# A change to a kernel

A Trainium2 kernel in Tile. Each change is traced through the code before it is run; then its result is given, and at the end why.

## The inputs

From the reference program:

~~~python
D_MODEL = 1024
BATCH = 1
SEQ = 512
DEPTH = 1
CTX_LEN = 256
GRID_W = 64
D_FF = 2816
N_MOD = 9
EPS = 1e-6
GDN_HEADS = D_MODEL // 128
GDN_HEAD_DIM = 128
GDN_WIDTH = GDN_HEADS * GDN_HEAD_DIM
CONV_K = 5
CHUNK = 64
POOL_WINDOWS = (2, 4, 8, 16)
POOL_GROUPS = len(POOL_WINDOWS)
POOL_WIDTH = D_MODEL // 2
POOL_GROUP_DIM = POOL_WIDTH // POOL_GROUPS
N_BRANCH = 2
QKV_END = 3 * GDN_WIDTH
AB_END = QKV_END + 4 * GDN_HEADS
GATE_END = AB_END + GDN_WIDTH
POOL_END = GATE_END + POOL_WIDTH
MIX_IN = POOL_END + N_BRANCH * D_MODEL
kernel_name = "hybrid_pool_gdn_macaron_dit"
_drawn_inputs = setup_inputs
def setup_inputs(seed: int = 0) -> dict:
    key = jax.random.key(seed)
    ks = jax.random.split(key, 24)
    f32 = jnp.float32
    def nrm(k, shape, fan_in):
        return jax.random.normal(k, shape, f32) * fan_in ** -0.5
    def gain(k, shape):
        return 1.0 + 0.02 * jax.random.normal(k, shape, f32)
    dt = jnp.exp(jax.random.uniform(ks[12], (DEPTH, 2, GDN_HEADS), f32, np.log(1e-3), np.log(1e-1)))
    return {
        "x": jax.random.normal(ks[0], (BATCH, SEQ, D_MODEL), f32),
        "c": jax.random.normal(ks[1], (BATCH, D_MODEL), f32),
        "ctx": jax.random.normal(ks[2], (BATCH, CTX_LEN, D_MODEL), f32),
        "c_ctx": jax.random.normal(ks[3], (D_MODEL,), f32),
        "w_ada": nrm(ks[4], (DEPTH, D_MODEL, N_MOD * D_MODEL), D_MODEL),
        "b_ada": 0.02 * jax.random.normal(ks[5], (DEPTH, N_MOD * D_MODEL), f32),
        "norm1_w": gain(ks[6], (DEPTH, D_MODEL)),
        "ffn1_w_in": nrm(ks[7], (DEPTH, D_MODEL, 2 * D_FF), D_MODEL),
        "ffn1_w_out": nrm(ks[8], (DEPTH, D_FF, D_MODEL), D_FF),
        "norm2_w": gain(ks[9], (DEPTH, D_MODEL)),
        "w_mix_in": nrm(ks[10], (DEPTH, D_MODEL, MIX_IN), D_MODEL),
        "conv_w": nrm(ks[11], (DEPTH, CONV_K, QKV_END), CONV_K),
        "a_log": jnp.log(jax.random.uniform(ks[13], (DEPTH, 2, GDN_HEADS), f32, 1.0, 16.0)),
        "dt_bias": dt + jnp.log(-jnp.expm1(-dt)),
        "gdn_norm_w": gain(ks[14], (DEPTH, GDN_HEAD_DIM)),
        "w_gdn_proj": nrm(ks[15], (DEPTH, GDN_WIDTH, D_MODEL), GDN_WIDTH),
        "pool_w": nrm(ks[16], (DEPTH, POOL_GROUPS, POOL_GROUP_DIM, POOL_GROUP_DIM), POOL_GROUP_DIM),
        "pool_scale": gain(ks[17], (DEPTH, POOL_WIDTH)),
        "w_pool_proj": nrm(ks[18], (DEPTH, POOL_WIDTH, D_MODEL), POOL_WIDTH),
        "w_mix_out": nrm(ks[19], (DEPTH, D_MODEL, D_MODEL), D_MODEL),
        "norm3_w": gain(ks[20], (DEPTH, D_MODEL)),
        "ffn2_w_in": nrm(ks[21], (DEPTH, D_MODEL, 2 * D_FF), D_MODEL),
        "ffn2_w_out": nrm(ks[22], (DEPTH, D_FF, D_MODEL), D_FF),
        "final_norm_w": gain(ks[23], (D_MODEL,)),
    }
def setup_inputs(seed=0):
    import zlib
    import numpy as np
    out = dict(_drawn_inputs(seed))
    spreads = {}
    factors = {'ctx': 4.516,
     'c_ctx': 4.424,
     'norm1_w': 6.365,
     'norm2_w': 5.582,
     'gdn_norm_w': 36.563,
     'pool_scale': 28.397,
     'norm3_w': 30.754,
     'final_norm_w': 8.107}
    for name, (base, spread) in spreads.items():
        noise = np.random.default_rng([zlib.crc32(name.encode()), seed]).standard_normal(out[name].shape)
        drawn = base * np.exp(spread * noise) if base else spread * noise
        out[name] = __import__('jax').numpy.asarray(drawn.astype(out[name].dtype))
    for name, factor in factors.items():
        out[name] = (out[name] * factor).astype(out[name].dtype)
    return out
~~~

## The kernel

This version passes the check below. Parts that the changes do not touch are left out, as marked.

~~~python
from contextlib import ExitStack
import numpy as np
import concourse.bass as bass
import concourse.tile as tile
from concourse import mybir
from concourse._compat import with_exitstack
F32 = mybir.dt.float32
F32R = mybir.dt.float32r
AF = mybir.ActivationFunctionType
ALU = mybir.AluOpType
AX = mybir.AxisListType
PSUM = bass.MemoryType.PSUM
DRAM = bass.MemoryType.DRAM
D = 1024
KT = 8
LAT = 512
CTX = 256
T = LAT + CTX
FF = 2816
NF = FF // 128
NP = NF // 2
EPS = 1e-6
QB = 8
AHEAD = 2
PAIRED = (0, 4, 1, 5, 2, 6, 3, 7)
G2 = ((0, 3), (3, 7), (7, 11))
WB = 4
H = 8
PARTS = {"lat": (0, LAT), "ctx": (LAT, CTX)}
BOTH = ("lat", "ctx")
ONLY = ("lat",)
R_BADA, R_N1, R_N2, R_N3, R_NF, R_PS, R_GN = 0, 72, 80, 88, 96, 104, 108
CHUNKS = ((4, 5, 0, 1, 2, 3), (5, 4, 3, 2, 1, 0))
C_TF, C_TB, C_SF, C_SB, C_CF, C_CB = range(6)
@with_exitstack
def layer_kernel(ctx, tc, a, out):
    nc = tc.nc
    act, dve, pool, pe, sp = nc.scalar, nc.vector, nc.gpsimd, nc.tensor, nc.sync
    base = ctx.enter_context(tc.tile_pool(name="base", bufs=1, reuse_waits="tile"))
    wp = ctx.enter_context(tc.tile_pool(name="wp", bufs=1, reuse_waits="tile"))
    ps = ctx.enter_context(tc.tile_pool(name="ps", bufs=8, space=PSUM))
    dr = ctx.enter_context(tc.tile_pool(name="dr", bufs=1, space=DRAM))
    def bank(tag="b"):
        return ps.tile([128, 512], F32, tag=tag, name=tag, bufs={"b": 4, "g": 2, "a": 2}[tag])
    turn = [0]
    def next_bank():
        turn[0] = (turn[0] + 1) % 4
        return bank("bgba"[turn[0]])
    xs_cm = tc.tile_pool(name="xs", bufs=1, reuse_waits="tile")
    xs = xs_cm.__enter__()
    hp_cm = tc.tile_pool(name="hp", bufs=1, side="right", reuse_waits="tile")
    hp = hp_cm.__enter__()
    hhi = hp.tile([128, KT, T], F32R, tag="hhi", name="hhi")
    hlo = hp.tile([128, KT, T], F32R, tag="hlo", name="hlo")
    bp_cm = tc.tile_pool(name="b12", bufs=1, side="right", reuse_waits="tile")
    bp = bp_cm.__enter__()
    cvec = bp.tile([16, 128], F32, name="cvec")
    sp.dma_start(out=cvec[0:8], in_=a["c"])
    sp.dma_start(out=cvec[8:16], in_=a["c_ctx"])
    ident = base.tile([128, 128], F32, name="ident")
    act.dma_start(out=ident, in_=a["consts"][0])
    xin_cm = tc.tile_pool(name="xin", bufs=1, reuse_waits="tile")
    xin = xin_cm.__enter__()
    tok = [xin.tile([128, D], F32, name=f"tok{i}") for i in range(6)]
    ssq = xs.tile([128, 6], F32, name="ssq")
    for i in range(6):
        src = a["x"][i * 128:(i + 1) * 128] if i < 4 else a["ctx"][(i - 4) * 128:(i - 3) * 128]
        sp.dma_start(out=tok[i], in_=src)
    ones = base.tile([128, 128], F32, name="ones")
    pool.memset(ones, 1.0)
    mhalf = base.tile([128, 32], F32, name="mhalf")
    pool.memset(mhalf, -0.5)
    sc = xs.tile([128, KT, 32], F32, name="sc")
    pool.memset(sc, 0.0)
    vb = bank("a")
    pe.transpose(vb[:, 0:16], cvec, ident[0:16, 0:16])
    for s in range(2):
        act.activation(out=sc[:, :, s], in_=vb[:, 8 * s:8 * s + 8], func=AF.Silu)
    rows = bp.tile([128, 2, 128], F32, name="rows")
    pool.memset(rows, 0.0)
    for r0, n, key in ((R_BADA, 72, "b_ada"), (R_N1, 8, "norm1_w"),
                       (R_N2, 8, "norm2_w"), (R_N3, 8, "norm3_w"), (R_NF, 8, "final_norm_w"),
                       (R_PS, 4, "pool_scale"), (R_GN, 1, "gdn_norm_w")):
        act.dma_start(out=rows[r0:r0 + n, 0, :], in_=a[key])
    act.dma_start(out=rows[0:120, 1, :], in_=a["conv_w"])
    vec = base.tile([128, 2, 128], F32, name="vec")
    vb = bank("a")
    pe.transpose(vb[:, 0:128], rows[:, 0, :], ident)
    pe.transpose(vb[:, 128:256], rows[:, 1, :], ident)
    dve.tensor_copy(out=vec.rearrange("p a b -> p (a b)"), in_=vb[:, 0:256])
    mods = base.tile([128, 72, 2], F32, name="mods")
    eff = base.tile([128, 4, KT, 2], F32, name="eff")
    def weights(src, k0, nk, c0, engs=(act, dve)):
        stg = wp.tile([128, KT, 128], F32, tag="stg", name="stg", bufs=2)
        sp.dma_start(out=stg[:, :nk], in_=src[k0 * 128:(k0 + nk) * 128, c0:c0 + 128].rearrange("(k p) m -> p k m", p=128))
        parts = [halves(stg[:, i:min(i + 4, nk)], *engs) for i in range(0, nk, 4)]
        return [(lambda k, e=e: parts[k // 4][e][:, k % 4]) for e in range(2)]
    def halves(w, first=act, second=dve):
        n = w.shape[1]
        hi = wp.tile([128, 4, 128], F32R, tag="whi", name="whi", bufs=WB)
        lo = wp.tile([128, 4, 128], F32R, tag="wlo", name="wlo", bufs=WB)
        (first.copy if first is act else first.tensor_copy)(out=hi[:, :n], in_=w)
        second.tensor_tensor(out=lo[:, :n], in0=w, in1=hi[:, :n], op=ALU.subtract)
        return hi[:, :n], lo[:, :n]
    def job(w, act_hi, act_lo, ks, parts, new=None):
        res = {p: (new or bank)() for p in parts}
        whi, wlo = w
        n = len(ks)
        for i, k in enumerate(ks):
            for j, (ww, hh) in enumerate(((whi, act_hi), (whi, act_lo), (wlo, act_hi))):
                for p in parts:
                    o, m = PARTS[p]
                    pe.matmul(res[p][:, :m], lhsT=ww(i), rhs=hh(k)[:, o:o + m],
                              start=(i == 0 and j == 0), stop=(i == n - 1 and j == 2))
        return res
    def ada(cts, tags="bb", room=None):
        for _ in ada_steps(cts, tags, room):
            pass
    def ada_steps(cts, tags="bb", room=None):
        b = bank(tags[0])
        for e, t in enumerate(cts):
            pl_, tag, bufs = room or (wp, "stg", 2)
            stg = pl_.tile([128, KT, 128], F32, tag=tag, name=tag, bufs=bufs)
            sp.dma_start(out=stg, in_=a["w_ada"][:, t * 128:(t + 1) * 128].rearrange("(k p) m -> p k m", p=128))
            for i in range(2):
                for j in range(4):
                    k = 2 * j + i
                    pe.matmul(b[32 * j:32 * j + 32, e * 128:(e + 1) * 128], lhsT=sc[:, k, :], rhs=stg[:, k, :],
                              start=(i == 0), stop=(i == 1))
        s = xs.tile([128, 256], F32, tag="ada", name="ada", bufs=1)
        dve.tensor_copy(out=s, in_=b[:, :256])
        yield
        b2 = bank(tags[1])
        for i in range(2):
            pe.transpose(b2[:, i * 128:(i + 1) * 128], s[:, i * 128:(i + 1) * 128], ident)
        r = xs.tile([128, 2, 2], F32, tag="adar", name="adar", bufs=2)
        dve.tensor_reduce(out=r, in_=b2[:, :256].rearrange("p (t j s) -> p t s j", t=2, j=4)[:, :, :2, :],
                          axis=AX.X, op=ALU.add)
        for i, t in enumerate(cts):
            dve.tensor_scalar(out=mods[:, t, :], in0=r[:, i, :], scalar1=vec[:, 0, R_BADA + t:R_BADA + t + 1],
                              scalar2=None, op0=ALU.add)
    def mod_scale(n, k, mod, rn):
        dve.tensor_scalar(out=eff[:, n, k, :], in0=mods[:, mod * 8 + k, :], scalar1=1.0,
                          scalar2=vec[:, 0, rn + k:rn + k + 1], op0=ALU.add, op1=ALU.mult)
    def mod_gate(n, mod, half):
        dve.tensor_scalar(out=eff[:, n], in0=mods[:, mod * 8:mod * 8 + 8, :], scalar1=0.5 if half else 1.0,
                          scalar2=None, op0=ALU.mult)
    def rstd_of(ssq, n, dim):
        v = wp.tile([128, 32], F32, tag="rs", name="rs", bufs=4)
        dve.tensor_scalar(out=v[:, :n], in0=ssq, scalar1=1.0 / dim, scalar2=EPS, op0=ALU.mult, op1=ALU.add)
        r = wp.tile([128, 32], F32, tag="rs", name="rs", bufs=4)
        pool.tensor_tensor(out=r[:, :n], in0=v[:, :n], in1=mhalf[:, :n], op=ALU.pow)
        return r
    def order(first, then):
        tc.add_manual_dep(then.ins, first.ins.name,
                          mybir.DependencyInfo(mybir.DependencyClass.NoSync, mybir.DependencyReason.DATA),
                          reason="the flags of the bank")
    def split_act(src, hi, lo):
        act.copy(out=hi, in_=src)
        dve.tensor_tensor(out=lo, in0=src, in1=hi, op=ALU.subtract)
    def norm_acc(tmp, acc, src, k, n, tag="sq", bufs=2):
        if k == 0:
            act.activation(out=acc[:, :n], in_=src, func=AF.Square)
        else:
            sq = tmp.tile([128, n], F32, tag=tag, name="sq", bufs=bufs)
            act.activation(out=sq, in_=src, func=AF.Square)
            dve.tensor_tensor(out=acc[:, :n], in0=acc[:, :n], in1=sq, op=ALU.add)
    def rstd_rows(tmp, acc, parts, ssq=None, tag="b", dtag=("diag", 1)):
        n = sum(PARTS[p][1] for p in parts)
        if ssq is None:
            ssq = bank(tag)
            for i in range(n // 128):
                pe.matmul(ssq[:, i:i + 1], lhsT=acc[:, i * 128:(i + 1) * 128], rhs=ones[:, 0:1])
        r = rstd_of(ssq[:, :n // 128], n // 128, D)
        diag = tmp.tile([128, n], F32, tag=dtag[0], name="diag", bufs=dtag[1])
        for i in range(n // 128):
            dve.tensor_scalar(out=diag[:, i * 128:(i + 1) * 128], in0=ident, scalar1=r[:, i:i + 1],
                              scalar2=None, op0=ALU.mult)
        bs, o = {}, 0
        for p in parts:
            m = PARTS[p][1]
            bs[p] = bank(tag)
            pe.matmul(bs[p][:, :m], lhsT=ones, rhs=diag[:, o:o + m])
            o += m
        return bs
    def modulated(tmp, rb, src, k, en, shift, parts, tag="nt", bufs=2, eng=dve):
        n = sum(PARTS[p][1] for p in parts)
        t = tmp.tile([128, n], F32, tag=tag, name="nt", bufs=bufs)
        for s, p in enumerate(parts):
            o, m = PARTS[p]
            eng.tensor_tensor(out=t[:, o:o + m], in0=src[:, o:o + m], in1=rb[p][:, :m], op=ALU.mult)
            act.activation(out=t[:, o:o + m], in_=t[:, o:o + m], func=AF.Identity, scale=eff[:, en, k, s:s + 1],
                           bias=mods[:, shift * 8 + k, s:s + 1])
        return t
    def products(n2, more):
        sz = 4 * n2
        per = KT * T // sz
        fh, fl = hhi.rearrange("p k t -> p (k t)"), hlo.rearrange("p k t -> p (k t)")
        res = []
        for j in range(8):
            src, i = ((fh, fl), j) if j < per else (more[:2], j - per) if j < 7 or len(more) == 2 else (more[2:], 0)
            res.append([t[:, i * sz:(i + 1) * sz].rearrange("p (k t) -> p k t", k=4) for t in src])
        return res
    def blocks_of(t, k, n2, dst):
        for j, x in zip((0, 7) if k < 4 else (1, 2), (t[:, :n2], t[:, n2:])):
            split_act(x, dst[j][0][:, k % 4], dst[j][1][:, k % 4])
    def blocks(dst):
        return lambda j, part, k: dst[(0, 7)[j] if k < 4 else (1, 2)[j]][part][:, k % 4]
    def combine(tmp, b11, b12, b21, b22, n2, put, bufs=1, eng=dve):
        def diff(x, y, name, t):
            if bufs:
                t = tmp.tile([128, n2], F32, tag=name, name=name, bufs=bufs)
            eng.tensor_tensor(out=t, in0=x, in1=y, op=ALU.subtract)
            return t
# ... lines 215 to 222 left out
    def combine_pair(tmp, t, kp, n2, dst, eng=dve):
        ta, tb = t[kp], t[kp + 4]
        combine(tmp, ta[:, :n2], ta[:, n2:], tb[:, :n2], tb[:, n2:], n2,
                lambda j, x: split_act(x, dst[j][0][:, kp], dst[j][1][:, kp]), 2, eng)
    def side_by_side(ws, outs, rhs, ks):
        for n, k in enumerate(ks):
            for w, o in zip(ws, outs):
                for e, (ww, part) in enumerate(((w[0], 0), (w[0], 1), (w[1], 0))):
                    for j, x in enumerate(o):
                        pe.matmul(x, lhsT=ww(k), rhs=rhs(j, part, k), start=n + e == 0, stop=n + e == len(ks) + 1)
            yield
    def plain(src, c0, rhs, n2, k0=0, nk=KT, tags=None):
        res = []
        for i in range(2):
            w = weights(src, k0, nk, c0 + 128 * i)
            res.append([(bank(tags[i]) if tags else next_bank())[:, :n2] for _ in range(2)])
            for _ in side_by_side([w], res[-1:], rhs, range(nk)):
                pass
        return res
    def quad_weights(tmp, deep, src, c0, rows=None):
        r0, nk = rows or (0, KT)
        nh = nk // 2
        h = []
        for i in range(2):
            stg = tmp.tile([128, 4, 256], F32, tag="qst", name="qst", bufs=2 + deep)
# ... lines 248 to 253 left out
        s1 = tmp.tile([128, 4, 128], F32, tag="qs1", name="qs1", bufs=1)[:, :nh]
        s2 = tmp.tile([128, 4, 128], F32, tag="qs2", name="qs2", bufs=deep)[:, :nh]
# ... lines 256 to 266 left out
    class Quads:
        def __init__(self, tmp, todo, deep):
            self.tmp, self.todo, self.ready, self.deep = tmp, list(todo), [], deep
        def begin(self):
            gen = quad_weights(self.tmp, self.deep, *self.todo.pop(0))
            self.ready = [gen, next(gen)]
        def __call__(self, rhs, n2):
            if not self.ready:
                self.begin()
            gen, w1 = self.ready
            self.ready = []
            return quad(self, gen, w1, next(gen), rhs, n2)
    def quad(quads, gen, w1, w6, rhs, n2):
        nh = w1[0].shape[1]
        A, B, C, E = (next_bank()[:, :n2] for _ in range(4))
        def prod(w, j, o, first):
            for k in range(nh):
                for i, (ww, part) in enumerate(((w[0], 0), (w[0], 1), (w[1], 0))):
                    pe.matmul(o, lhsT=ww[:, k], rhs=rhs(j, part, k), start=first and k + i == 0, stop=k + i == nh + 1,
                              skip_group_check=not first)
        def q(name="q"):
            return quads.tmp.tile([128, n2], F32, tag="q", name=name, bufs=QB)
# ... lines 289 to 299 left out
        w2, w3 = next(gen), next(gen)
        prod(w2, 1, A, False)
        prod(w3, 2, C, False)
        c12 = q()
        dve.tensor_tensor(out=c12, in0=u2, in1=C, op=ALU.add)
        w4 = next(gen)
        if quads.todo:
            quads.begin()
        prod(w4, 3, E, False)
        dve.tensor_tensor(out=u2, in0=u2, in1=E, op=ALU.add)
        return [[A, c12], [u2, c22]]
    xT = xs.tile([128, KT, T], F32, name="xT")
    ehi = xs.tile([128, 6 * T], F32R, tag="ehi", name="ehi")
    elo = xs.tile([128, 6 * T], F32R, name="elo")
    rhs1 = products(T // 2, (ehi, elo, bp.tile([128, 2 * T], F32R, name="bhi"), bp.tile([128, 2 * T], F32R, name="blo")))
    adx_cm = tc.tile_pool(name="adx", bufs=1, side="right", reuse_waits="tile")
    adx = adx_cm.__enter__()
    for i in range(6):
        sq = xin.tile([128, D], F32, tag="sq", name="sq", bufs=1)
# ... lines 319 to 327 left out
    with tc.tile_pool(name="pl", bufs=1, reuse_waits="tile") as pl:
        rb = rstd_rows(pl, None, BOTH, ssq, "g")
        rows_ = {}
        for p in BOTH:
            rows_[p] = pl.tile([128, PARTS[p][1]], F32, name="row" + p)
# ... lines 333 to 337 left out
        for n in range(KT + AHEAD):
            if n < KT:
                k = PAIRED[n]
                ada((k, 8 + k), "aa", (adx, "adx", 5))
                mod_scale(0, k, 1, R_N1)
            n -= AHEAD
# ... lines 344 to 354 left out
    def ffn(fp, w_in, w_out, rhs, parts, groups, res, gate, last_hook, trickle, first, deep, before_last=None, final=None):
# ... lines 356 to 359 left out
        def project_seq(g):
            return [] if g[1] - g[0] == 1 else [(w_out, 128 * m, (2 * g[0], 2 * (g[1] - g[0]))) for m in range(0, KT, 2)]
        def project7(fs, last):
            for m in range(0, KT, 2):
                c = quads(lambda j, part, k: (ahi, alo)[part][fs[2 * k]][:, j], n2)
                for i in range(2):
# ... lines 366 to 372 left out
                    if last:
                        last_hook(m + i)
                if not last:
                    trickle()
        def whole(j, part, k):
            return rhs[j][part][:, k]
        seq = []
        for g, (g0, g1) in enumerate(groups):
            for pr in range(max(g0, 1), g1):
                out = g and pr == g0
                seq += [(w_in, 256 * pr)] + out * project_seq(groups[g - 1]) + [(w_in, FF + 256 * pr)]
        quads = Quads(fp, seq + project_seq(groups[-1]), deep)
        quads.begin()
        for g0, g1 in groups:
            pairs = range(g0, g1)
            for pr in pairs:
                src = quads(whole, n2) if pr else first[0]
                g = [[fp.tile([128, n2], F32, tag="q", name="q", bufs=QB) if i + j == 0 or not pr else src[i][j]
                      for j in range(2)] for i in range(2)]
                for i, j in ((0, 0), (0, 1), (1, 1), (1, 0)):
                    act.activation(out=g[i][j], in_=src[i][j], func=AF.Silu)
                if pr == g0 and todo:
                    project7(todo, False)
                trickle()
                u = quads(whole, n2) if pr else first[1]
                hi = fp.tile([128, 7, n2], F32R, tag="ahi", name="ahi", bufs=most)
                lo = fp.tile([128, 7, n2], F32R, tag="alo", name="alo", bufs=most)
                ahi[2 * pr], alo[2 * pr] = hi, lo
                def put(j, x):
                    split_act(x, hi[:, j], lo[:, j])
                for i, j in ((0, 0), (0, 1), (1, 1), (1, 0)):
                    dve.tensor_tensor(out=g[i][j], in0=g[i][j], in1=u[i][j], op=ALU.mult)
                if final and pr == NP - 1:
                    for i in range(4):
                        put(i, g[i // 2][i % 2])
                else:
                    put(0, g[0][0])
                    put(2, g[1][1])
                    put(1, g[1][0])
                    combine(fp, g[0][0], g[0][1], g[1][0], g[1][1], n2, put, deep - 1)
                trickle()
            todo = [f for pr in pairs for f in (2 * pr, 2 * pr + 1)]
        if final:
            final(*([t[2 * NP - 2][:, 0:4].rearrange("p (f s) t -> p f (s t)", f=2) for t in (ahi, alo)]))
        else:
            before_last()
            project7(todo, True)
    fp_cm = tc.tile_pool(name="fp1", bufs=1, reuse_waits="tile")
    fp = fp_cm.__enter__()
    def last_pair(ahi, alo):
        acc = xs.tile([128, T], F32, tag="ehi", name="acc")
        wo = xs.tile([128, 2, 2, D], F32R, tag="elo", name="wo")
        for c in range(2):
            stg = wp.tile([128, KT, 128], F32, tag="stg", name="stg", bufs=2)
            w = stg.rearrange("p (k c) m -> p k (c m)", k=2)
            sp.dma_start(out=w, in_=a["ffn1_w_out"][FF - 256:FF, c * 512:(c + 1) * 512].rearrange("(k p) m -> p k m", p=128))
            split_act(w, wo[:, 0, :, c * 512:(c + 1) * 512], wo[:, 1, :, c * 512:(c + 1) * 512])
        w_first.extend(weights(a["w_mix_in"], 0, KT, c) for c in (3 * D, D))
        for k in range(KT):
            mod_scale(2, k, 4, R_N2)
        for s, p in enumerate(BOTH):
            o, n = PARTS[p]
            c = slice(o, o + n)
            for m in range(KT):
                x = xT[:, m, c]
                b = (bank("a") if s else next_bank())[:, :n]
                for _ in side_by_side([[lambda k, e=e: wo[:, e, k, 128 * m:128 * m + 128] for e in range(2)]], [[b]],
                                      lambda _, part, k: (ahi, alo)[part][:, k, c], range(2)):
                    pass
                dve.scalar_tensor_tensor(out=x, in0=b, scalar=eff[:, 1, m, s:s + 1], in1=x, op0=ALU.mult, op1=ALU.add)
                norm_acc(fp, acc[:, c], x, m, n, "qst", 3)
            if s == 0:
                sp.dma_start(out=x_dram, in_=xT[:, :, :LAT])
            rb = rstd_rows(fp, acc[:, c], (p,), tag="g", dtag=("qst", 3))[p][:, :n]
            for k in range(KT):
                t = fp.tile([128, n], F32, tag="qst", name="nt", bufs=3)
                shift = mods[:, 24 + k, s:s + 1]
                dve.scalar_tensor_tensor(out=t, in0=xT[:, k, c], scalar=eff[:, 2, k, s:s + 1], in1=rb, op0=ALU.mult, op1=ALU.mult)
                act.activation(out=hhi[:, k, c], in_=t, func=AF.Identity, bias=shift)
                dve.scalar_tensor_tensor(out=hlo[:, k, c], in0=t, scalar=shift, in1=hhi[:, k, c], op0=ALU.add, op1=ALU.subtract)
    w_first = []
    x_dram = dr.tile([128, KT, LAT], F32, name="x_dram")
    LATE = 2
    ada_left = [(t, t + 1) for t in range(16, 72, 2)]
    ada_open = []
    def trickle():
        for g in ada_open:
            next(g, None)
            if len(ada_left) == 24:
                mod_gate(1, 2, True)
        ada_open.clear()
        if len(ada_left) > LATE:
            ada_open.append(ada_steps(ada_left.pop(0)))
            next(ada_open[0])
    trickle()
    ffn(fp, a["ffn1_w_in"], a["ffn1_w_out"], rhs1, BOTH, [(i, min(i + 2, NP)) for i in range(0, NP, 2)], lambda m: xT[:, m, :],
        lambda m, s: eff[:, 1, m, s:s + 1], None, trickle, first, 1, final=last_pair)
    while ada_left:
        ada(ada_left.pop(0), "ag")
    mod_gate(3, 5, False)
    fp_cm.__exit__(None, None, None)
    xs_cm.__exit__(None, None, None)
    EH, EG = (act, pool), (act, dve)
    u_hi, u_lo = (lambda k: hhi[:, k]), (lambda k: hlo[:, k])
    w_mix = a["w_mix_in"]
    def bc(ap, shape):
        return ap.to_broadcast(shape)
    sm_cm = tc.tile_pool(name="sm", bufs=1, reuse_waits="tile")
    sm = sm_cm.__enter__()
    pj_cm = tc.tile_pool(name="pj", bufs=1, reuse_waits="tile")
    pj = pj_cm.__enter__()
    kf, qf, vf = {}, {}, {}
    def conv_silu(w, tl, parts, dst, r=None):
        r = r or job(w, u_hi, u_lo, range(KT), parts)
        raw = pj.tile([128, 776], F32, tag="raw", name="raw", bufs=1)
        cv = pj.tile([128, 772], F32, tag="cv", name="cv", bufs=1)
        n = 772 if len(parts) == 2 else 512
        tap = [vec[:, 1, 24 * t + tl:24 * t + tl + 1] for t in range(5)]
        pool.memset(raw[:, 0:2], 0.0)
        pool.memset(raw[:, 514:518], 0.0)
        act.copy(out=raw[:, 2:514], in_=r["lat"][:, :512])
        act.activation(out=cv[:, 0:512], in_=r["lat"][:, :512], func=AF.Copy, scale=tap[2])
        if len(parts) == 2:
            pool.memset(raw[:, 774:776], 0.0)
            pool.memset(cv[:, 512:516], 0.0)
            act.copy(out=raw[:, 518:774], in_=r["ctx"][:, :256])
            act.activation(out=cv[:, 516:772], in_=r["ctx"][:, :256], func=AF.Copy, scale=tap[2])
        for t in (0, 1, 3, 4):
            dve.scalar_tensor_tensor(out=cv[:, :n], in0=raw[:, t:t + n], scalar=tap[t], in1=cv[:, :n],
                                     op0=ALU.mult, op1=ALU.add)
        act.activation(out=dst[:, 0:512], in_=cv[:, 0:512], func=AF.Silu)
        if len(parts) == 2:
            act.activation(out=dst[:, 512:768], in_=cv[:, 516:772], func=AF.Silu)
    def head(h):
        for c0, tl, parts, store, tag, bufs in ((D, 8, BOTH, kf, "kf", 4), (0, 0, ONLY, qf, "qf", 4), (2 * D, 16, BOTH, vf, "vf", 2)):
            store[h] = pj.tile([128, T if len(parts) == 2 else LAT], F32, tag=tag, name=tag, bufs=bufs)
            if h == 0 and c0 == D:
                conv_silu(None, tl, parts, store[h], res_k)
            else:
                conv_silu(weights(w_mix, 0, KT, c0 + 128 * h, EH), tl + h, parts, store[h])
    def col(d, c, h):
        return d * 48 + c * 8 + h
    dtb = sm.tile([128, 2, 1, 8], F32, name="dtb")
    nega = sm.tile([128, 2, 1, 8], F32, name="nega")
    sp.dma_start(out=dtb.rearrange("p a b c -> p (a b c)"),
                        in_=a["dt_bias"].rearrange("a b -> (a b)").partition_broadcast(128))
    sp.dma_start(out=nega.rearrange("p a b c -> p (a b c)"),
                        in_=a["a_log"].rearrange("a b -> (a b)").partition_broadcast(128))
    act.activation(out=nega, in_=nega, func=AF.Exp)
    dve.tensor_scalar(out=nega, in0=nega, scalar1=-1.0, scalar2=None, op0=ALU.mult)
    res, res_k = ({p: bank() for p in BOTH} for _ in range(2))
    for p in BOTH:
        c = slice(PARTS[p][0], sum(PARTS[p]))
        for _ in side_by_side(w_first, [[r[p][:, :PARTS[p][1]]] for r in (res, res_k)],
                              lambda _, part, k: (hhi, hlo)[part][:, k, c], range(KT)):
            pass
    cumd = dr.tile([96, 128], F32, name="cumd")
    beta = sm.tile([128, 96], F32, name="beta")
    ecum = sm.tile([128, 96], F32, name="ecum")
    necum = sm.tile([128, 96], F32, name="necum")
    bwst = sm.tile([128, 6, 8, 2], F32, name="bwst")
    ncumc = sm.tile([128, 96], F32, name="ncumc")
    etot = sm.tile([128, 96], F32, name="etot")
    with tc.tile_pool(name="gp", bufs=1, reuse_waits="tile") as gp:
        cumc = gp.tile([128, 96], F32, name="cumc")
        wst = gp.tile([128, 96], F32, name="wst")
        tri = gp.tile([128, 6, 128], F32, name="tri")
        sp.dma_start(out=tri, in_=a["consts"][1:7].rearrange("i p f -> p i f"))
        abT = gp.tile([32, T], F32, name="abT")
# ... lines 542 to 547 left out
        ab = gp.tile([128, 4, 6, 8], F32, name="ab")
        dve.tensor_copy(out=ab, in_=b[:, 0:192].rearrange("p (c g h) -> p g c h", c=6, g=4))
        act.activation(out=beta, in_=ab[:, 0:2].rearrange("p g c h -> p (g c h)"), func=AF.Sigmoid)
        z = gp.tile([128, 2, 6, 8], F32, name="z")
# ... lines 552 to 554 left out
        sp_ = gp.tile([128, 96], F32, name="sp_")
        s1 = gp.tile([128, 96], F32, name="s1")
        s2 = gp.tile([128, 96], F32, name="s2")
        s3 = gp.tile([128, 96], F32, name="s3")
# ... lines 559 to 568 left out
        g = gp.tile([128, 2, 6, 8], F32, name="g")
# ... lines 570 to 593 left out
        rt = gp.tile([96, 128], F32, name="rt")
        dve.tensor_copy(out=rt, in_=b[0:96, 0:128])
        sp.dma_start(out=cumd, in_=rt)
    y_dram = dr.tile([4, 128, LAT], F32, name="y_dram")
    head(0)
    with tc.tile_pool(name="pb", bufs=1, reuse_waits="tile") as pb:
        phi = pb.tile([128, 4, 512], F32R, name="phi")
        plo = pb.tile([128, 4, 512], F32R, name="plo")
        pw = pb.tile([128, 4, 128], F32, name="pw")
        sp.dma_start(out=pw, in_=a["pool_w"].rearrange("(g p) m -> p g m", p=128))
        pwh = pb.tile([128, 4, 128], F32R, name="pwh")
        pwl = pb.tile([128, 4, 128], F32R, name="pwl")
        split_act(pw, pwh, pwl)
        for g2 in range(2):
            wh = pb.tile([128, KT, 256], F32R, tag="wh", name="wh", bufs=1)
            ws = pb.tile([128, KT, 256], F32, tag="ws", name="ws", bufs=2)
            sp.dma_start(out=ws, in_=w_mix[:, 4128 + 256 * g2:4384 + 256 * g2].rearrange("(k p) m -> p k m", p=128))
            wl = pb.tile([128, KT, 256], F32R, tag="wl", name="wl", bufs=1)
# ... lines 612 to 621 left out
        for g in range(4):
            iv = pb.tile([128, LAT], F32, tag="iv", name="iv", bufs=2)
            sp.dma_start(out=iv, in_=a["inv_area"][g].partition_broadcast(128))
            wst_ = pb.tile([128, 4, LAT], F32, tag="wst", name="wst", bufs=2)
            sp.dma_start(out=wst_, in_=a["window"][g].rearrange("(t p) m -> p t m", p=128))
            win = pb.tile([128, 4, LAT], F32R, tag="win", name="win", bufs=1)
# ... lines 628 to 632 left out
            df = pb.tile([128, LAT], F32, tag="df", name="df", bufs=2)
            dve.tensor_tensor(out=df, in0=r, in1=iv, op=ALU.mult)
            dh = pb.tile([128, LAT], F32R, tag="dh", name="dh")
            dl = pb.tile([128, LAT], F32R, tag="dl", name="dl")
            split_act(df, dh, dl)
            pr = job((lambda i: pwh[:, g], lambda i: pwl[:, g]), lambda k: dh, lambda k: dl, range(1), ONLY, lambda: bank("g"))
            y = pb.tile([128, LAT], F32, tag="df", name="df", bufs=2)
# ... lines 640 to 642 left out
    mp_cm = tc.tile_pool(name="mp", bufs=1, reuse_waits="tile")
    mp = mp_cm.__enter__()
    cum_rows = cumd.rearrange("(d c h) t -> d h c t", d=2, c=6)
    bg_dram = dr.tile([2 * KT, 128, LAT], F32, name="bg_dram")
    yg_dram = dr.tile([H, 128, LAT], F32, name="yg_dram")
    eye32 = mp.tile([128, 32], F32, name="eye32")
    sp.dma_start(out=eye32, in_=a["consts"][7, :, 0:32])
    first16 = mp.tile([128, 1], F32, name="first16")
    sp.dma_start(out=first16, in_=a["consts"][7, :, 32:33])
    powers = mp.tile([128, 10], F32, name="powers")
# ... lines 653 to 655 left out
    def g4(shape, name):
        return mp.tile(shape, F32, tag="g4", name=name, bufs=3)
    def s1(shape, name):
        return mp.tile(shape, F32, tag="s1", name=name, bufs=2)
    def units(t, n):
        return t.rearrange("p (u c) -> p u c", c=n)
    def front(h):
        kt = mp.tile([128, 6, 128], F32, tag="kt", name="kt", bufs=3)
        ss = mp.tile([128, 10], F32, tag="ss", name="ss", bufs=2)
        for c0, n in ((0, 4), (4, 2)):
# ... lines 666 to 669 left out
            for c in range(c0, c0 + n):
                sq = mp.tile([128, 128], F32, tag="sq", name="sq", bufs=2)
# ... lines 672 to 675 left out
        for c in range(4):
            sq = mp.tile([128, 128], F32, tag="sq", name="sq", bufs=2)
            act.activation(out=sq, in_=b[:, c * 128:(c + 1) * 128], func=AF.Square, accum_out=ss[:, 6 + c:7 + c])
        nv = mp.tile([128, 10], F32, tag="nv", name="nv", bufs=2)
        dve.tensor_scalar(out=nv[:, 0:6], in0=ss[:, 0:6], scalar1=EPS, scalar2=None, op0=ALU.add)
        dve.tensor_scalar(out=nv[:, 6:10], in0=ss[:, 6:10], scalar1=EPS, scalar2=128.0, op0=ALU.add, op1=ALU.mult)
        rr = mp.tile([128, 10], F32, tag="rr", name="rr", bufs=3)
        pool.tensor_tensor(out=rr, in0=nv, in1=powers, op=ALU.pow)
        r2 = mp.tile([128, 6], F32, tag="r2", name="r2", bufs=2)
        dve.reciprocal(out=r2, in_=nv[:, 0:6])
        bs = mp.tile([128, 2, 6], F32, tag="bs", name="bs", bufs=3)
        pool.tensor_tensor(out=bs, in0=beta.rearrange("p (d c h) -> p h d c", d=2, c=6)[:, h],
                           in1=bc(r2.unsqueeze(1), [128, 2, 6]), op=ALU.mult)
        nbs = mp.tile([128, 2, 6], F32, tag="nbs", name="nbs", bufs=2)
        pool.tensor_scalar(out=nbs, in0=bs, scalar1=-1.0, scalar2=None, op0=ALU.mult)
        w2 = mp.tile([128, 6, 2], F32, tag="w2", name="w2", bufs=3)
# ... lines 692 to 695 left out
        vt = mp.tile([128, 6, 128], F32, tag="vt", name="vt", bufs=3)
# ... lines 697 to 703 left out
    def invert(h):
        bs, nbs = st[h][3:5]
        crow = []
        for d in range(2):
            t = mp.tile([128, 6, 128], F32, tag="row", name="crow", bufs=3)
            sp.dma_start(out=t, in_=cum_rows[d, h].partition_broadcast(128))
            crow.append(t)
        L = mp.tile([128, 12, 128], F32, tag="L", name="L", bufs=2)
        aqk = mp.tile([128, 8, 128], F32, tag="aqk", name="aqk", bufs=2)
        arg = mp.tile([128, 2, 6, 128], F32, tag="arg", name="arg", bufs=1)
# ... lines 714 to 733 left out
        for d in range(2):
            aq = aqk[:, d * 4:d * 4 + 4]
            dve.tensor_tensor(out=aq, in0=b.rearrange("p (c x) -> p c x", c=4), in1=arg[:, d, 0:4], op=ALU.mult)
            pool.affine_select(out=aq, in_=aq, pattern=[[0, 4], [1 - 2 * d, 128]], compare_op=ALU.is_ge, fill=0.0,
                               base=0, channel_multiplier=2 * d - 1)
        pool.memset(L[64:128, 0:6, 0:64], 0.0)
        st[h] += [L, aqk]
# ... lines 741 to 754 left out
        def blocks(t):
            return t.rearrange("p (s x) -> p s x", s=2)[:, :, 0:512].rearrange("p s (r c) -> p s r c", c=32)[:, :, 0:16, 0:16]
        av, tv = blocks(au), blocks(ti)
        yield
        for j in range(15):
            r, n = 15 - j, j + 1
            tm = mp.tile([128, 128], F32, tag="tm", name="tm", bufs=1)
# ... lines 762 to 765 left out
        U_ = g4([128, 32, 32], "tr1")
        dve.transpose(out=U_.rearrange("p a b -> p (a b)"), in_=ti[:, 0:1024])
        T_ = g4([128, 32, 32], "tr2")
        dve.transpose(out=T_, in_=ti[:, 0:1024].rearrange("p (x y) -> p y x", y=32))
        yield
        TN = mp.tile([128, 12, 64], F32, tag="TN", name="TN", bufs=1)
        U = mp.tile([128, 12, 64], F32, tag="U", name="U", bufs=1)
# ... lines 773 to 830 left out
    def scan(h):
        kt, vt, rr, bs, _, w2, L, aqk = st[h]
        S = None
        ot = mp.tile([128, 4, 128], F32, tag="ot", name="ot", bufs=1)
        for s in range(6):
            chunk = (CHUNKS[0][s], CHUNKS[1][s])
            lat = s >= 2
            def two(b, d):
                return b[:, d * 128:(d + 1) * 128]
            if s > 0:
# ... lines 841 to 843 left out
                R = mp.tile([128, 2, 128], F32, tag="rv", name="R", bufs=3)
# ... lines 845 to 863 left out
            if s < 5:
                vw = mp.tile([128, 2, 128], F32, tag="rv", name="vw", bufs=3)
                dve.tensor_tensor(out=vw, in0=b[:, :256].rearrange("p (i x) -> p i x", i=2),
                                  in1=bc(w2[:, s].unsqueeze(2), [128, 2, 128]), op=ALU.mult)
            if lat:
                vn = mp.tile([128, 2, 128], F32, tag="rv", name="vn", bufs=3)
                act.activation(out=vn[:, 0], in_=two(b, 0), func=AF.Copy, scale=bs[:, 0, chunk[0]:chunk[0] + 1])
                act.copy(out=vn[:, 1], in_=two(b, 1))
            if s < 5:
                b = bank("g")
                for d, c in enumerate(chunk):
                    pe.matmul(two(b, d), lhsT=kt[:, c], rhs=vw[:, d])
                Sn = mp.tile([128, 2, 128], F32, tag="S", name="S", bufs=2)
                sf = Sn.rearrange("p i x -> p (i x)")
                if s == 0:
                    act.copy(out=sf, in_=b[:, :256])
                else:
                    for d, c in enumerate(chunk):
                        q = col(d, c, h)
                        act.activation(out=Sn[:, d], in_=S[:, d], func=AF.Copy, scale=etot[:, q:q + 1])
                    dve.tensor_tensor(out=sf, in0=sf, in1=b[:, :256], op=ALU.add)
            if lat:
                for d, c in enumerate(chunk):
                    pe.matmul(two(ob, 2 + int(c != lo)), lhsT=aqk[:, d * 4 + c], rhs=vn[:, d])
                dst = ot[:, 0:4:3] if lo == 0 else ot[:, 1:3]
                dve.tensor_tensor(out=dst, in0=dst, in1=ob[:, 256:512].rearrange("p (k x) -> p k x", k=2), op=ALU.add)
            if s < 5:
                S = Sn
            yield
        so = mp.tile([128, 4], F32, tag="so", name="so", bufs=1)
        sq = mp.tile([128, 4, 128], F32, tag="yo", name="sqo", bufs=1)
        for c in range(4):
            act.activation(out=sq[:, c], in_=ot[:, c], func=AF.Square, scale=rr[:, 6 + c:7 + c], accum_out=so[:, c:c + 1])
        r = rstd_of(so, 4, 128)
        pool.tensor_tensor(out=r[:, 0:4], in0=r[:, 0:4], in1=rr[:, 6:10], op=ALU.mult)
        for c in range(4):
            act.activation(out=ot[:, c], in_=ot[:, c], func=AF.Copy, scale=r[:, c:c + 1])
        b = bank("g")
        for c in range(4):
            pe.transpose(b[:, c * 128:(c + 1) * 128], ot[:, c], ident)
        y = mp.tile([128, LAT], F32, tag="yo", name="y", bufs=1)
        dve.scalar_tensor_tensor(out=y, in0=b, scalar=vec[:, 0, R_GN:R_GN + 1], in1=sgate[h], op0=ALU.mult, op1=ALU.mult)
        sp.dma_start(out=yg_dram[h], in_=y)
    sgate = {}
    def gate(h):
        r = job(weights(w_mix, 0, KT, 3 * D + 32 + 128 * h, EG), u_hi, u_lo, range(KT), ONLY)
        sgate[h] = mp.tile([128, LAT], F32, tag="sgate", name="sgate", bufs=2)
        act.activation(out=sgate[h], in_=r["lat"], func=AF.Silu)
    def branch_gates():
        jobs = []
        for m in range(2 * KT):
            def one(m=m):
                r = job(weights(w_mix, 0, KT, 4640 + 128 * m, EG), u_hi, u_lo, range(KT), ONLY)
                t = mp.tile([128, LAT], F32, tag="bgate", name="bgate", bufs=1)
                act.copy(out=t, in_=r["lat"])
                sp.dma_start(out=bg_dram[m], in_=t)
            jobs.append(one)
        return jobs
    extra = branch_gates()
    ORDER = "sfifsisiissiis"
    SHARE = (3, 2, 0, 0, 0, 0, 0, 0, 6, 5)
    for k in range(-2, H):
        stages = {c: g(i) for c, g, i in (("s", scan, k), ("f", front, k + 2), ("i", invert, k + 1)) if 0 <= i < H}
        for c in ORDER:
            if c in stages:
                next(stages[c], None)
        for c in "sfi":
            for _ in stages.get(c, ()):
                pass
        if k >= -1 and k + 3 < H:
            head(k + 3)
        if 0 <= k + 1 < H:
            gate(k + 1)
        for f in extra[:SHARE[k + 2]]:
            f()
        extra = extra[SHARE[k + 2]:]
    assert not extra
    mp_cm.__exit__(None, None, None)
    pj_cm.__exit__(None, None, None)
    sm_cm.__exit__(None, None, None)
    xs2 = ctx.enter_context(tc.tile_pool(name="xs2", bufs=1, reuse_waits="tile"))
    xl = xs2.tile([128, KT, LAT], F32, name="xl")
    acc2 = xs2.tile([128, LAT], F32, name="acc2")
    mg_cm = tc.tile_pool(name="mg", bufs=1, reuse_waits="tile")
    mg = mg_cm.__enter__()
    def m2(name, bufs=2):
        return mg.tile([128, LAT], F32, tag=name, name=name, bufs=bufs)
    zhi, zlo = hhi[:, :, 0:LAT], hlo[:, :, 0:LAT]
    with tc.tile_pool(name="yp", bufs=1, reuse_waits="tile") as yp:
        yghi = yp.tile([128, KT, LAT], F32R, name="yghi")
        yglo = yp.tile([128, KT, LAT], F32R, name="yglo")
        yphi = yp.tile([128, 4, LAT], F32R, name="yphi")
        yplo = yp.tile([128, 4, LAT], F32R, name="yplo")
        pooled = yp.tile([128, KT, LAT], F32, name="pooled")
        for g in range(4):
            t = m2("yg", 2)
            sp.dma_start(out=t, in_=y_dram[g])
            split_act(t, yphi[:, g], yplo[:, g])
        for m in range(0, KT, 2):
            for e in range(2):
                gp_ = m2("gp")
                sp.dma_start(out=gp_, in_=bg_dram[m + e])
                act.activation(out=gp_, in_=gp_, func=AF.Sigmoid)
                y = job(weights(a["w_pool_proj"], 0, 4, 128 * (m + e)), lambda k: yphi[:, k], lambda k: yplo[:, k], range(4), ONLY)["lat"]
                dve.tensor_tensor(out=pooled[:, m + e], in0=gp_, in1=y, op=ALU.mult)
        for h in range(H):
            t = m2("yg", 2)
            sp.dma_start(out=t, in_=yg_dram[h])
            split_act(t, yghi[:, h], yglo[:, h])
        sp.dma_start(out=xl, in_=x_dram)
        for m in range(0, KT, 2):
            for e in range(2):
                gg_ = m2("gg")
                sp.dma_start(out=gg_, in_=bg_dram[KT + m + e])
                act.activation(out=gg_, in_=gg_, func=AF.Sigmoid)
                y = job(weights(a["w_gdn_proj"], 0, KT, 128 * (m + e)), lambda k: yghi[:, k], lambda k: yglo[:, k], range(KT), ONLY, next_bank)["lat"]
                dve.tensor_tensor(out=gg_, in0=gg_, in1=y, op=ALU.mult)
                yp_ = pooled[:, m + e]
                dve.tensor_tensor(out=yp_, in0=yp_, in1=gg_, op=ALU.add)
                split_act(yp_, zhi[:, m + e], zlo[:, m + e])
    mg_cm.__exit__(None, None, None)
    e2 = ctx.enter_context(tc.tile_pool(name="e2", bufs=1, reuse_waits="tile"))
    ehi = e2.tile([128, 4 * LAT], F32R, name="ehi2")
    elo = e2.tile([128, 4 * LAT], F32R, name="elo2")
    mn_cm = tc.tile_pool(name="mn", bufs=1, reuse_waits="tile")
    mn = mn_cm.__enter__()
    for m in range(0, KT, 2):
        for e in range(2):
            r = job(weights(a["w_mix_out"], 0, KT, 128 * (m + e)), lambda k: zhi[:, k], lambda k: zlo[:, k], range(KT), ONLY, next_bank)["lat"]
            dve.scalar_tensor_tensor(out=xl[:, m + e], in0=r, scalar=eff[:, 3, m + e, 0:1], in1=xl[:, m + e],
                                     op0=ALU.mult, op1=ALU.add)
            norm_acc(mn, acc2, xl[:, m + e], m + e, LAT)
    ws = [weights(a["ffn2_w_in"], 0, KT, c) for c in (0, 128)]
    for k in range(KT):
        mod_scale(2, k, 7, R_N3)
    mod_gate(1, 8, True)
    rb = rstd_rows(mn, acc2, ONLY)
    rhs2 = products(LAT // 2, (ehi, elo))
# ... lines 1002 to 1012 left out
    with tc.tile_pool(name="fp2", bufs=1, reuse_waits="tile") as fp:
        late = []
        def room():
            hp_cm.__exit__(None, None, None)
            p = ctx.enter_context(tc.tile_pool(name="op", bufs=1, side="right", reuse_waits="tile"))
            late.append(p)
            late.append(p.tile([128, 4, D], F32, name="ot"))
        def finish(m):
            p, ot = late
            norm_acc(p, acc2, xl[:, m], m, LAT)
            y = p.tile([128, LAT], F32, tag="xw", name="xw", bufs=2)
            act.activation(out=y, in_=xl[:, m], func=AF.Copy, scale=vec[:, 0, R_NF + m:R_NF + m + 1])
            b = bank()
            for c in range(4):
                pe.transpose(b[:, c * 128:(c + 1) * 128], y[:, c * 128:(c + 1) * 128], ident)
            act.copy(out=ot[:, :, m * 128:(m + 1) * 128], in_=b.rearrange("p (c x) -> p c x", c=4))
# ... lines 1029 to 1041 left out
def make_consts():
    i = np.arange(128)
    p, f = i[:, None], i[None, :]
    small = np.zeros((128, 128))
    small[:, 0:32] = p % 32 == f[:, 0:32]
    small[:, 32] = i % 32 < 16
    m = [p == f, p <= f, p >= f, p > f, p < f, (p <= f) * 1.0 - (p <= 63), (p >= f) * 1.0 - (p >= 64), small]
    return np.stack([np.asarray(t, np.float32) for t in m])
def make_window():
    t = np.arange(512)
    r, c = t // 64, t % 64
    out = []
    for w in (2, 4, 8, 16):
        def near(i, n):
            lo, hi = np.clip(i - w // 2, 0, n), np.clip(i + w // 2, 0, n)
            return (i[:, None] >= lo[None, :]) & (i[:, None] < hi[None, :])
        m = (near(r, 8) & near(c, 64)).astype(np.float32)
        out.append(m - np.diag(m.sum(0)))
    return np.stack(out).astype(np.float32)
def make_inv_area():
    r = np.arange(8)
    cidx = np.arange(64)
    rows = []
    for w in (2, 4, 8, 16):
        nr = np.clip(r + w // 2, 0, 8) - np.clip(r - w // 2, 0, 8)
        ncol = np.clip(cidx + w // 2, 0, 64) - np.clip(cidx - w // 2, 0, 64)
        rows.append((1.0 / (nr[:, None] * ncol[None, :])).reshape(-1))
    return np.stack(rows).astype(np.float32)
SHAPES = {
# ... lines 1071 to 1077 left out
def host_arrays(inputs):
    arrays = {k: np.ascontiguousarray(np.asarray(inputs[k])).reshape(s) for k, s in SHAPES.items()}
    arrays["consts"] = make_consts()
    arrays["inv_area"] = make_inv_area()
    arrays["window"] = make_window()
    return arrays
def kernel(**inputs):
    import concourse.bacc as bacc
    from concourse.bass_utils import run_bass_kernel_spmd
    arrays = host_arrays(inputs)
    nc = bacc.Bacc("TRN2", target_bir_lowering=False, num_devices=1)
    aps = {k: nc.dram_tensor(f"in_{k}_dram", v.shape, F32, kind="ExternalInput").ap() for k, v in arrays.items()}
    o = nc.dram_tensor("out_0_dram", (1, LAT, D), F32, kind="ExternalOutput").ap()
    with tile.TileContext(nc) as tc:
        layer_kernel(tc, aps, o)
    r = run_bass_kernel_spmd(nc, [{f"in_{k}_dram": v for k, v in arrays.items()}], core_ids=[0])
    return r.results[0]["out_0_dram"]
~~~

## The check

Each version is built for the chip and then run in the instruction-level simulator with its race detector on. The run must end, and the outputs must be finite and agree with the reference within bounds. A version can fail by a data race, a semaphore race, a deadlock, NaN or inf, wrong values, a read of memory that it has not written, or a refusal by the build. The simulator fills memory that was never written with NaN and refuses most reads of bytes that still belong to an earlier tile. Tile gives a tile its slot at its first write; tiles of one tag take their slots in the order in which the code first writes them, while other ready work may be reordered; a deadlock over slots is found when the kernel is built.

## Change 1, to the kernel above

~~~diff
--- before.py
+++ after.py
@@ -70,7 +70,7 @@
     pool.memset(ones, 1.0)
     mhalf = base.tile([128, 32], F32, name="mhalf")
     pool.memset(mhalf, -0.5)
-    sc = xs.tile([128, KT, 32], F32, name="sc")
+    sc = base.tile([128, KT, 32], F32, name="sc")
     pool.memset(sc, 0.0)
     vb = bank("a")
     pe.transpose(vb[:, 0:16], cvec, ident[0:16, 0:16])
@@ -127,13 +127,13 @@
                     k = 2 * j + i
                     pe.matmul(b[32 * j:32 * j + 32, e * 128:(e + 1) * 128], lhsT=sc[:, k, :], rhs=stg[:, k, :],
                               start=(i == 0), stop=(i == 1))
-        s = xs.tile([128, 256], F32, tag="ada", name="ada", bufs=1)
+        s = wp.tile([128, 256], F32, tag="ada", name="ada", bufs=1)
         dve.tensor_copy(out=s, in_=b[:, :256])
         yield
         b2 = bank(tags[1])
         for i in range(2):
             pe.transpose(b2[:, i * 128:(i + 1) * 128], s[:, i * 128:(i + 1) * 128], ident)
-        r = xs.tile([128, 2, 2], F32, tag="adar", name="adar", bufs=2)
+        r = wp.tile([128, 2, 2], F32, tag="adar", name="adar", bufs=2)
         dve.tensor_reduce(out=r, in_=b2[:, :256].rearrange("p (t j s) -> p t s j", t=2, j=4)[:, :, :2, :],
                           axis=AX.X, op=ALU.add)
         for i, t in enumerate(cts):
@@ -428,6 +428,8 @@
             sp.dma_start(out=w, in_=a["ffn1_w_out"][FF - 256:FF, c * 512:(c + 1) * 512].rearrange("(k p) m -> p k m", p=128))
             split_act(w, wo[:, 0, :, c * 512:(c + 1) * 512], wo[:, 1, :, c * 512:(c + 1) * 512])
         w_first.extend(weights(a["w_mix_in"], 0, KT, c) for c in (3 * D, D))
+        while ada_left or ada_open:
+            trickle()
         for k in range(KT):
             mod_scale(2, k, 4, R_N2)
         for s, p in enumerate(BOTH):
@@ -452,13 +454,14 @@
                 dve.scalar_tensor_tensor(out=hlo[:, k, c], in0=t, scalar=shift, in1=hhi[:, k, c], op0=ALU.add, op1=ALU.subtract)
     w_first = []
     x_dram = dr.tile([128, KT, LAT], F32, name="x_dram")
-    LATE = 2
-    ada_left = [(t, t + 1) for t in range(16, 72, 2)]
+    LATE = 0
+    ada_left = [(t, t + 1) for t in range(16, 40, 2)]
+    ada_late = [(t, t + 1) for t in range(40, 72, 2)]
     ada_open = []
     def trickle():
         for g in ada_open:
             next(g, None)
-            if len(ada_left) == 24:
+            if len(ada_left) == len(range(24, 40, 2)):
                 mod_gate(1, 2, True)
         ada_open.clear()
         if len(ada_left) > LATE:
@@ -467,9 +470,6 @@
     trickle()
     ffn(fp, a["ffn1_w_in"], a["ffn1_w_out"], rhs1, BOTH, [(i, min(i + 2, NP)) for i in range(0, NP, 2)], lambda m: xT[:, m, :],
         lambda m, s: eff[:, 1, m, s:s + 1], None, trickle, first, 1, final=last_pair)
-    while ada_left:
-        ada(ada_left.pop(0), "ag")
-    mod_gate(3, 5, False)
     fp_cm.__exit__(None, None, None)
     xs_cm.__exit__(None, None, None)
     EH, EG = (act, pool), (act, dve)
@@ -922,6 +922,7 @@
     extra = branch_gates()
     ORDER = "sfifsisiissiis"
     SHARE = (3, 2, 0, 0, 0, 0, 0, 0, 6, 5)
+    ADA_SHARE = (0, 0, 2, 2, 3, 3, 3, 3, 0, 0)
     for k in range(-2, H):
         stages = {c: g(i) for c, g, i in (("s", scan, k), ("f", front, k + 2), ("i", invert, k + 1)) if 0 <= i < H}
         for c in ORDER:
@@ -936,8 +937,12 @@
             gate(k + 1)
         for f in extra[:SHARE[k + 2]]:
             f()
+        for cts in ada_late[:ADA_SHARE[k + 2]]:
+            ada(cts)
+        ada_late = ada_late[ADA_SHARE[k + 2]:]
         extra = extra[SHARE[k + 2]:]
-    assert not extra
+    assert not extra and not ada_late
+    mod_gate(3, 5, False)
     mp_cm.__exit__(None, None, None)
     pj_cm.__exit__(None, None, None)
     sm_cm.__exit__(None, None, None)
~~~

### Trace

1. Hunks in order.
   - `sc` moves from `xs` to `base` (8·32·4 = 1024 B per partition).
   - In `ada_steps`, `s` (1024 B, one slot) and `r` (16 B, two slots) move from `xs` to `wp`, tags "ada" and "adar".
   - `last_pair` gains `while ada_left or ada_open: trickle()`.
   - `LATE` becomes 0, `ada_left` covers 16..39, new `ada_late` covers 40..71, and the `mod_gate(1, 2, True)` test becomes `len(range(24, 40, 2))`.
   - The loop over `ada_left` with tags "ag" and `mod_gate(3, 5, False)` leave the end of ffn1.
   - The head loop gains `ADA_SHARE` and `ada(cts)` (banks "b", tag "stg" in `wp`). The assert grows, and `mod_gate(3, 5, False)` follows the loop.

2. Lifetime of what `ada` reads late. The head loop runs after `xs_cm.__exit__`, and `sm` then opens over that room. Does `ada_steps` still touch anything of `xs`? It uses `bank`, `wp`, `sc`, `s`, `r`, `ident`, `vec`, `mods`. `ident`, `vec` and `mods` come from `base`, `sc` now does too, and `s` and `r` come from `wp`. No printed line rebinds any of these closure names: `s1`, `g`, `b` and `r` are rebound outside, but `ada_steps` assigns its own `b`, `s` and `r` and uses neither of the others. The late call reads live memory.

3. Who writes `sc`? `pool.memset(sc, 0.0)` covers all 32 columns, then two `act.activation(out=sc[:, :, s], ...)` write columns 0 and 1. The stationary operand is `sc[:, k, :]`, 32 columns, all written. `base` already hands out tiles after `xs` opens (`ones`, `mhalf`), so a tile there at that point is no new form.

4. Trip counts of `trickle`. `ada_left` is (16,17)..(38,39), 12 pairs. The first call pops 1, leaving 11. Calls 2, 3 and 4 leave 10, 9 and 8. Call 5 first finishes the fourth pair (22,23). The length is then 8 and `len(range(24, 40, 2))` is 8, so `mod_gate(1, 2, True)` runs with mods 16..23 complete. It then pops to 7. The old code fired at 24 of 28, also after four pops, so the moment is the same.

   Is `eff[:, 1]` ready for ffn1's first projection? Call 1 precedes `ffn`; pairs 0 and 1 give two calls each, making five before the group that starts at pair 2 runs `project7(todo, False)`. The gate is traced by then. The update lines inside `project7` are left out, but they come no earlier than this.

5. Could the gate fire twice or with a half-finished pair? It sits inside `for g in ada_open`, and the length is 8 with an open generator only at call 5. No.

6. The new `while` in `last_pair`. The printed calls number 1 + 22 (two per pair) + 5·4 (four groups' worth of `m` at each of five group starts) = 43. Twelve pops and one closing call need 13, so both lists are empty at `last_pair` and the loop body never runs. Had it run, each call closes the open one and `len > 0` pops, so it would end. `w_first` holding all four "whi" and "wlo" slots is therefore no obstacle; `ada` takes none of those.

7. Values needed in `last_pair`: `mod_scale(2, k, 4, R_N2)` reads mods 32..39 and `shift = mods[:, 24 + k, ...]` reads 24..31. Both fall inside 16..39, complete by call 13. Mods 0..15 come from the setup loop with `ada((k, 8 + k), "aa", ...)`.

8. Late trips. `range(40, 72, 2)` has 16 pairs, and `ADA_SHARE` sums 2+2+3+3+3+3 = 16. k = -2 indexes entry 0: no pairs. k = 0 indexes 2: (40,41), (42,43). k = 2 indexes 4: pairs from 48, 50, 52. k = 5 indexes 7: 66, 68, 70. k = 7 indexes 9: none, list empty. The assert holds, and ten entries match ten trips.

9. Readers of mods 40..71. `mod_gate(3, 5, False)` reads 40..47 after the loop; `eff[:, 3]` is first used in the `w_mix_out` loop, later still. `mod_scale(2, k, 7, R_N3)` reads 56..63 and `mod_gate(1, 8, True)` reads 64..71, both after. Shift 48..55 can be read only in the omitted lines 1002 to 1012 or later. The printed parts of the head loop read none of these columns.

10. Slots for late `ada`. "stg" has two slots: `ada` fills one for each of its two tiles, and the matmuls reading them come before any later writer in code. `weights` in `head`, `gate` and `branch_gates` reads its stage in the `halves` called right there. "b" has four banks. `ada` takes `b`, copies it to `s`, takes `b2` and reduces it, and nothing stays open because `ada` exhausts the generator. By then the stage generators have also been drained. Tag "ada" with one slot: the transposes of pair n read `s` before the copy of pair n+1 writes it. Among these tags no holder waits on a later tile of its own tag.

11. PSUM flags. For each quadrant j and column block e there is a start at i = 0 and an accumulate at i = 1. The PSUM page of the Trainium skill says a first matmul clears bits over the whole bank on its quadrants. Block e = 1 starts only after block e = 0 has ended in that quadrant, so no open sum is lost. All M = 32 rows of each quadrant are written, so the copy of `b[:, :256]` sees 128 written partitions. The copy, reduce and transposes keep their operands' memories: VectorE has one PSUM input and SBUF outputs.

12. Space. During ffn1 the same bytes merely change pool. From the mix phase on, `base` gains 1024 B and `wp` about 1056 to 1088 B. Mix phase before the change, printed tiles: base 3008, wp 25088, hp 49152, sm about 2432, pj about 32832, mp about 90880, together about 203392. Against about 208 KiB this leaves about 9,400, or about 7,300 after the change, for `s1` tiles and other omitted ones. The pool phase has printed `pb` tiles of 92160, giving about 206784 after the change, with about 6,000 left for omitted tiles. fp2 cannot be totalled because `most` and `n2` are left out. Nothing printed exceeds the limit, but the total cannot be formed, so this remains an open risk.

13. Weighing. Counts, names, value order and lifetimes all agree. The riskiest new access is the late matmul `lhsT=sc[:, k, :]` after `xs` has closed; `sc = base.tile(...)` closes it. The remaining doubt is roughly 2 KiB more in crowded phases whose tiles are partly unseen, which would show as a build refusal. The forecast is that the version passes.

Verdict before the run: it passes the check (chance of passing: 83 in 100).

### Result

The version passed the check. It also gave the right result on a Trainium2 chip.

## Why change 1 passed

A near version read memory that it had not written, or went out of bounds:

~~~text
RuntimeError: Attempt to read data for sbuf tensor mods_123 (id: 22) accessed memory that's uninitialized
~~~

From that version to this one:

~~~diff
--- before.py
+++ after.py
@@ -429,4 +429,6 @@
             split_act(w, wo[:, 0, :, c * 512:(c + 1) * 512], wo[:, 1, :, c * 512:(c + 1) * 512])
         w_first.extend(weights(a["w_mix_in"], 0, KT, c) for c in (3 * D, D))
+        while ada_left or ada_open:
+            trickle()
         for k in range(KT):
             mod_scale(2, k, 4, R_N2)
@@ -453,5 +455,5 @@
     w_first = []
     x_dram = dr.tile([128, KT, LAT], F32, name="x_dram")
-    LATE = 2
+    LATE = 0
     ada_left = [(t, t + 1) for t in range(16, 40, 2)]
     ada_late = [(t, t + 1) for t in range(40, 72, 2)]
@@ -469,6 +471,4 @@
     ffn(fp, a["ffn1_w_in"], a["ffn1_w_out"], rhs1, BOTH, [(i, min(i + 2, NP)) for i in range(0, NP, 2)], lambda m: xT[:, m, :],
         lambda m, s: eff[:, 1, m, s:s + 1], None, trickle, first, 1, final=last_pair)
-    while ada_left:
-        ada(ada_left.pop(0), "ag")
     fp_cm.__exit__(None, None, None)
     xs_cm.__exit__(None, None, None)
~~~

The easiest break is coverage of `mods`. `last_pair` runs `mod_scale(2, k, 4, R_N2)`, which reads columns 32 to 39, and takes its shift from 24 to 31. All twelve pairs in `ada_left` must be finished by then. `LATE = 0` lets `trickle` pop all twelve. The printed calls before `last_pair` number 1 + 22 + 20 = 43 and 13 are enough, so the added `while ada_left or ada_open` finds both lists empty and is only a backstop.

The near version kept `LATE = 2` with the same twelve pairs. `trickle` then stopped with (36, 37) and (38, 39) still queued, and the loop `ada(ada_left.pop(0), "ag")` computed them only after `ffn` had returned. So `mod_scale` with `k` = 4 to 7 read columns 36 to 39 before any write. The message names `mods_123` as uninitialized but no column or instruction; that read is the likely one. The rule, from the code and the message, is that a tile's columns must be written earlier in the code than their reader.

The starting kernel also had `LATE = 2`, but its last two pairs were columns 68 to 71, which `last_pair` does not read.

The late calls are safe because `sc`, `s` and `r` now live in `base` and `wp`, which outlive `xs`.

The trace in hindsight. The forecast was right. Steps 6 and 7 decided it: 43 calls against 13 needed, and columns 24 to 39 complete before `last_pair`. Step 2 closed the lifetime of `sc`, and step 8 the 16 late pairs. Recounted: `mod_gate(1, 2, True)` at call 5, `ADA_SHARE` summing to 16, and the printed totals of 203392 and 206784 bytes. The result settles step 12's open doubt about space: the build found room in the phases whose tiles are partly left out. Step 4 leaned on unseen lines of `project7`, and step 9 on unseen lines 1002 to 1012; the pass agrees with both.

To carry over. When a queue of deferred computations is split or shortened, recount which entries its leave-behind threshold keeps back, and check that no reader before the final drain needs their columns.
